# A change to a kernel

A Trainium2 kernel in raw Bass. Each change is traced through the code before it is run; then its result is given, and at the end why.

## The inputs

From the reference program:

~~~python
D_MODEL = 2048
BATCH = 1
SEQ = 512
DEPTH = 1
DEC_BATCH = 8
DEC_SEQ = 4
PAST_LEN = 1024
PAGE_SIZE = 128
N_HEADS = 8
HEAD_DK = 64
HEAD_DV = 2 * HEAD_DK
QK_COLS = N_HEADS * 2 * HEAD_DK
ATTN_WIDTH = N_HEADS * HEAD_DV
ROPE_DIMS = HEAD_DK // 4
ROPE_THETA = 500000.0
Q_BLOCK = 128
NEG_INF = -1e30
SSM_WIDTH = D_MODEL // 2
SSM_GROUP = 16
SSM_GROUPS = SSM_WIDTH // SSM_GROUP
SSM_STATE = 64
DT_MIN = 1e-3
DT_MAX = 1e-1
PEER_HEADS = 8
PEER_KEYS = 128
PEER_EXPERTS = PEER_KEYS * PEER_KEYS
PEER_DKEY = 256
PEER_TOPK = 16
PEER_BLOCK = 128
PLE_DIM = 256
RMS_EPS = 1e-6
V_END = 2 * QK_COLS + ATTN_WIDTH
U_END = V_END + SSM_WIDTH
IN_COLS = U_END + 2 * D_MODEL
kernel_name = 'diffattn_s5_peer_hybrid_step'
~~~

The reference program's inputs, by name, type and shape:

~~~text
x_prompt: float32 [1, 512, 2048]
x_sample: float32 [8, 4, 2048]
cache_k: float32 [1, 80, 128, 8, 128]
cache_v: float32 [1, 80, 128, 8, 128]
state_ssm_re: float32 [1, 8, 64, 64]
state_ssm_im: float32 [1, 8, 64, 64]
page_table: int32 [8, 8]
p_prompt: float32 [1, 1, 512, 256]
p_sample: float32 [1, 8, 4, 256]
g_mix: float32 [1, 2048]
w_in: float32 [1, 2048, 8192]
g_q: float32 [1, 2, 64]
g_k: float32 [1, 2, 64]
lambda_q: float32 [1, 2, 64]
lambda_k: float32 [1, 2, 64]
g_head: float32 [1, 128]
w_attn_up: float32 [1, 1024, 2048]
ssm_a_re: float32 [1, 64, 64]
ssm_a_im: float32 [1, 64, 64]
ssm_log_dt: float32 [1, 64]
ssm_b_re: float32 [1, 64, 64, 16]
ssm_b_im: float32 [1, 64, 64, 16]
ssm_c_re: float32 [1, 64, 16, 64]
ssm_c_im: float32 [1, 64, 16, 64]
ssm_d: float32 [1, 64, 16]
w_glu: float32 [1, 1024, 4096]
w_out: float32 [1, 2048, 2048]
g_ffn: float32 [1, 2048]
peer_w_query: float32 [1, 2048, 2048]
peer_sub_keys: float32 [1, 2, 128, 128]
peer_u: float32 [1, 16384, 2048]
peer_v: float32 [1, 16384, 2048]
g_ple: float32 [1, 2048]
w_ple: float32 [1, 256, 2048]
w_ple_gate: float32 [1, 2048, 2048]
~~~

## The kernel

This version passes the check below. Parts that the changes do not touch are left out, as marked.

~~~python
import math
from contextlib import ExitStack
import numpy as np
import concourse.bass as bass
from concourse import mybir
F32 = mybir.dt.float32
F32R = mybir.dt.float32r
U32 = mybir.dt.uint32
I32 = mybir.dt.int32
ACT = mybir.ActivationFunctionType
ALU = mybir.AluOpType
AX = mybir.AxisListType
ds = bass.ds
P = 128
D_MODEL = 2048
KT = D_MODEL // P
NP = 512
NB, NQ = 8, 4
NS = NB * NQ
TOK = NP + NS
HALF = TOK // 2
# ... lines 22 to 25 left out
NPG = 8
# ... lines 27 to 29 left out
ST = G // 2
CT = G * GC // P
LO, HI = 32, 16
PK = 128
TOPK = 16
NE = PK * PK
PLE = 256
EPS = 1e-6
# ... lines 38 to 47 stand in the diff
UNIT = 4
RING = 4
PI = float(np.pi)
TWO_PI_A = 6.28125
TWO_PI_B = float(2 * np.pi - 6.28125)
ROUND = 12582912.0
CONST_COLS = [("ident", 128), ("ones", 128), ("block_ones", 128), ("rot", 128), ("causal", 128), ("iota", 128),
              ("cos", TOK), ("sin", TOK), ("pair_sum", NS), ("sample_mask", NQ), ("map_one", 1), ("map_two", 1),
              ("iota16", 16), ("eps", 1), ("stack", NS)]
# ... lines 57 to 62 left out
def shape_constants():
# ... lines 64 to 67 left out
    put("ident", np.eye(P, dtype=np.float32))
# ... lines 69 to 92 left out
    rows = 32 * (h % 4) + 8 * (h // 4) + 4 * m + t
# ... lines 94 to 102 left out
    put("stack", np.tile(np.eye(NS, dtype=np.float32), (P // NS, 1)))
    put("eps", np.full((P, 1), EPS, np.float32))
    return c
class Space:
    def __init__(self, nc, tag):
        self.nc, self.tag, self.stack, self.sems_ = nc, tag, ExitStack(), []
# ... lines 109 to 115 left out
    def sb(self, name, shape, dt=F32):
        return self.stack.enter_context(self.nc.sbuf_tensor(f"{self.tag}_{name}", shape, dt))
    def ps(self, name, shape, dt=F32):
        return self.stack.enter_context(self.nc.psum_tensor(f"{self.tag}_{name}", shape, dt))
    def sem(self, name):
        self.sems_.append(self.nc.alloc_semaphore(f"{self.tag}_{name}"))
        return self.sems_[-1]
    def sems(self, name, n):
        return [self.sem(f"{name}{i}") for i in range(n)]
# ... lines 125 to 128 left out
        self.eng, self.sem, self.n, self.i, self.per, self.k = eng, sem, 0, 0, 0, 0
# ... lines 130 to 134 left out
    def did(self, ins):
        ins.then_inc(self.sem, 1)
        self.k += 1
        if not self.per:
            self.n, self.k = self.n + 1, 0
    def wait(self):
        self.eng.wait_ge(self.sem, self.i * self.per + (self.n + self.k))
    def step(self, ins):
        self.did(ins)
        self.wait()
# ... lines 145 to 153 left out
class Stream:
    def __init__(self, s):
# ... lines 156 to 158 left out
        self.landed = s.sems("w_landed", RING)
# ... lines 160 to 166 left out
    def split_hi(self, e, i, per, u, nk=UNIT):
# ... lines 168 to 170 left out
        e.activation(self.hi[:, s, 0:nk, :], self.raw[:, s, 0:nk, :], ACT.Copy).then_inc(self.hi_done, 1)
# ... lines 172 to 176 left out
    def multiply(self, e, i, per, u, acc, act, kt0, first, last, nk=UNIT, col=0, width=HALF, n=2):
        s = u % RING
        e.wait_ge(self.rest_done, i * per + (RING + u + 1))
        for k in range(nk):
            for w, a in ((self.hi, 0), (self.hi, 1), (self.rest, 0)):
                for h in range(n):
                    mm = e.matmul(acc[:, h, 0:width], w[:, s, k, :],
# ... lines 184 to 186 left out
        mm.then_inc(self.used, 1)
# ... lines 188 to 198 left out
class Norm:
# ... lines 200 to 228 left out
    def split(self, e):
# ... lines 230 to 232 left out
        with e.Fori(0, KT // 2) as i:
            for j in range(2):
                e.wait_ge(self.scaled_ready, i * 2 + (j + 1))
                e.activation(self.out[:, ds(i * 2 + j, 1), 0, :], self.scaled[:, j:j + 1, :],
                             ACT.Copy).then_inc(self.hi_ready, 1)
    def tensor(self, e):
        for k in range(KT):
            e.wait_ge(self.sq_ready, k + 1)
            for h in range(2):
                mm = e.matmul(self.total[:, h, 0:HALF], self.c("ones"), self.sq[:, k % 2, h * HALF:(h + 1) * HALF],
                              start=k == 0, stop=k == KT - 1)
            mm.then_inc(self.sq_used, 1)
# ... lines 245 to 263 left out
def stage_prepare(k):
    nc = k.nc
    with Space(nc, "prep") as s:
        xT = s.sb("xT", [P, KT, TOK])
        x_in = s.sems("x_in", KT)
# ... lines 269 to 272 left out
        def _(e):
            for t in range(KT):
                e.dma_start(xT[:, t, :], k.x_dram[:, t, :]).then_inc(x_in[t], 16)
# ... lines 276 to 290 left out
def stage_ssm_input(k):
    nc = k.nc
    with Space(nc, "ssmin") as s:
# ... lines 294 to 314 left out
        U = D_MODEL // P // UNIT
# ... lines 316 to 465 left out
        def _(e):
            w.credit_used(e)
            def turn(n):
                if n >= 2:
                    e.wait_ge(bb_free, n - 1)
                part, T8 = n // CT, n % CT
                tile = bb[:, part, T8 * 4:T8 * 4 + 4, :].rearrange("p t c -> p (t c)") if part < 2 else \
                    c_nat[:, part - 2, T8, :, :].rearrange("p r q -> p (r q)")
                e.transpose(pp[:, n % 2, 0:P], tile, k.c("ident")).then_inc(bb_turned, 1)
# ... lines 475 to 489 left out
def stage_scan(k):
    nc = k.nc
    with Space(nc, "scan") as s:
# ... lines 493 to 515 left out
        U = KT // UNIT
# ... lines 517 to 598 left out
        def _(e):
# ... lines 600 to 622 left out
            def body1(i, first=False, last=False):
                for q in range(4):
# ... lines 625 to 635 left out
                    if q == 1:
                        e.activation(d_stage[:], k.c("ident"), ACT.Copy,
                                     scale=k.ssm_d_col[:, ds(i, 1)]).then_inc(d_staged, 1)
# ... lines 639 to 656 left out
        def _(e):
            w.credit_used(e)
            e.sem_inc(y_done, 4)
            def drive(i, q):
                e.wait_ge(staged, i * 8 + (2 * q + 2))
                e.wait_ge(bu_free, i * 4 + (q + 1))
                for c in range(2):
                    mm = e.matmul(bu[q % 2][:, c, :], b_stage[q % 4][:, c, :],
                                  k.uT[:, ds(i + q // 4, 1), 0:NP].rearrange("p o n -> p (o n)"), start=True, stop=True)
                mm.then_inc(bu_ready, 1)
            def respond(i, q):
# ... lines 668 to 670 left out
                for c in range(2):
                    mm = e.matmul(y[:], c_stage[q][:, c, :], h[:, q % 2, c, :], start=q == 0 and c == 0, stop=False)
# ... lines 673 to 694 left out
def stage_scan_sample(k):
    nc = k.nc
    with Space(nc, "samp") as s:
# ... lines 698 to 705 left out
        rows = s.sb("rows", [P, 2, 2, P])
        h0 = s.sb("h0", [P, 2, ST, NB])
        x = s.sb("x", [P, 3, ST, NB])
        last = s.sb("last", [P, 2, 2, 4, ST])
        out_rows = s.sb("out_rows", [P, 2, 3, P])
        ys = s.sb("ys", [P, CT, NS])
        rows_in, zero_done, staged, bu_ready, bu_free = (s.sem(x_) for x_ in
# ... lines 713 to 776 left out
                    e.transpose(tp[:, n % 2, 0:P], rows[:, c, hf, :], k.c("ident")).then_inc(turned_sem, 1)
# ... lines 778 to 784 left out
                                    k.c("ident")).then_inc(turned_sem, 1)
                    else:
                        e.transpose(tp[0:ST, n % 2, 0:P], k.fin[:, c, :], k.c("ident")).then_inc(turned_sem, 1)
# ... lines 788 to 853 left out
def stage_attention_prompt(k):
    nc = k.nc
    with Space(nc, "att") as s:
# ... lines 857 to 863 left out
        turn = s.sb("turn", [P, TOK])
# ... lines 865 to 892 left out
        U = KT // UNIT
# ... lines 894 to 898 left out
        def heads(e, norm, both, last, chain=None, per=0, loop=True):
# ... lines 900 to 979 left out
        def _(e):
# ... lines 981 to 988 left out
            def squares(i, s, j, after_values=True):
# ... lines 990 to 993 left out
                for h in range(2):
                    mm = e.matmul(ss[:, h, 0:HALF], k.c("block_ones"), sq[:, h * HALF:(h + 1) * HALF],
                                  start=True, stop=True)
                mm.then_inc(ss_ready, 1)
            def rotate(i, s, j):
                e.wait_ge(normed_ready, at(i, s, 2, j + 1))
                for h in range(2):
                    mm = e.matmul(ss[:, h, 0:HALF], k.c("rot"), normed[:, h * HALF:(h + 1) * HALF],
# ... lines 1002 to 1018 left out
            def turn_weights(i, s, b):
# ... lines 1020 to 1023 left out
                for kb in range(b + 1):
                    mm = e.transpose(tw[:, kb, :], e_buf[:, b % 2, 0, kb * P:(kb + 1) * P], k.c("ident"))
                mm.then_inc(tw_ready, 1)
            def values(i, s, b):
# ... lines 1028 to 1030 left out
                for kb in range(b + 1):
                    mm = e.matmul(o[:, b * P:(b + 1) * P], v_rows[:, kb, :], wT[:, b % 2, kb, :],
# ... lines 1033 to 1164 left out
        def _(e):
# ... lines 1166 to 1178 left out
            def scale(i, s, j):
# ... lines 1180 to 1226 left out
def stage_attention_sample(k):
    nc = k.nc
    with Space(nc, "dec") as s:
# ... lines 1230 to 1240 left out
        O = s.ps("O", [P, 2, 512])
# ... lines 1242 to 1272 left out
        def _(e):
            def scores(n):
# ... lines 1275 to 1283 left out
                for last in range(2):
                    for j in range(4):
                        h, r = 4 * last + j, slice(32 * j, 32 * j + 32)
                        mm = e.matmul(fresh(n)[r, :], q_wide[:, b, h, :], k.qk_sample[:, 1, h, n * NQ:(n + 1) * NQ],
                                      start=last == 0, stop=last == 1)
                mm.then_inc(s_done, 1)
            def turn(n):
                e.wait_ge(o_copied, n + 1)
                for h in range(NH):
                    mm = e.matmul(weights(n)[:, h, :], o_rows[:, h * P:(h + 1) * P], k.c("stack"), start=True, stop=True)
                mm.then_inc(o_turned, 1)
            scores(0)
            for n in range(NB):
# ... lines 1297 to 1314 left out
                for a in range(2):
                    mm = e.matmul(O[0:NS, a, :], wT[0:NQ, NPG, :], v_new[:, b, a * 512:(a + 1) * 512],
# ... lines 1317 to 1372 left out
def stage_mix(k):
    nc = k.nc
    LAG = 4
    with Space(nc, "mix") as s:
# ... lines 1377 to 1391 left out
        gate_in = [s.sems(f"gate_in{g}", 2) for g in range(2)]
        gate_sig, gate_used = s.sems("gate_sig", 2), s.sems("gate_used", 2)
        part_read = s.sems("part_read", 3)
        sig_ready, mix_ready, mix_stored = s.sem("sig_ready"), s.sem("mix_ready"), s.sems("mix_stored", 2)
# ... lines 1396 to 1399 left out
        U = CT // UNIT
# ... lines 1401 to 1439 left out
        def _(e):
            w.credit_used(e)
            def square_sum(h):
# ... lines 1443 to 1445 left out
                for a in range(2):
                    mm = e.matmul(ss[:, a, 0:HALF], k.c("ones"), sq[:, h % 2, a * HALF:(a + 1) * HALF],
                                  start=True, stop=True)
                mm.then_inc(ss_ready, 1)
# ... lines 1450 to 1468 left out
        def _(e):
# ... lines 1470 to 1477 left out
            def head_hi(h):
                e.wait_ge(scaled_ready, h + 1)
                e.activation(k.att[:, h, 0, :], scaled[:, h % 2, :], ACT.Copy).then_inc(hi_ready, 1)
# ... lines 1481 to 1492 left out
            for t in range(CT):
                e.activation(ys[:, t, 0, :], y_raw[:, t, :], ACT.Copy).then_inc(y_hi, 1)
# ... lines 1495 to 1524 left out
        def _(e):
# ... lines 1526 to 1528 left out
            def scale(h):
# ... lines 1530 to 1548 left out
            def att_part(c):
# ... lines 1550 to 1558 left out
                e.tensor_tensor(mix[:, c % 2, :], a_part[:], kept(c), ALU.add).then_inc(mix_ready, 1)
# ... lines 1560 to 1575 left out
def stage_out(k):
    nc = k.nc
    with Space(nc, "wout") as s:
# ... lines 1579 to 1581 left out
        x_in, raw_in, hi_ready, rest_ready = s.sem("x_in"), s.sems("raw_in", 4), s.sem("hi_ready"), s.sem("rest_ready")
        acc_free = s.sem("acc_free")
        block = s.block()
        U = KT // UNIT
        PER = 2 * U
        @block.sync
        def _(e):
# ... lines 1589 to 1595 left out
            e.dma_start(k.xT[:], k.x_dram).then_inc(x_in, 16)
# ... lines 1597 to 1608 left out
        def _(e):
            for t in range(KT):
                e.wait_ge(raw_in[t % 4], 16 * (t // 4 + 1))
                e.activation(k.act[:, t, 0, :], raw[:, t % 4, :], ACT.Copy).then_inc(hi_ready, 1)
# ... lines 1613 to 1633 left out
        def _(e):
# ... lines 1635 to 1640 left out
            with e.Fori(0, KT // 2) as i:
                for a in range(2):
                    w.wait_used(e, i, PER, (a + 1) * U)
                    x = k.xT[:, ds(i * 2 + a, 1), :].rearrange("p o (a n) -> p (o a) n", a=2)
                    e.tensor_tensor(x, x, acc[a][:, :, 0:HALF], ALU.add).then_inc(acc_free, 1)
# ... lines 1646 to 1661 left out
class Area:
    def __init__(self, tensor):
        self.tensor, self.at = tensor, 0
    def take(self, *shape, dt=F32):
        n = math.prod(shape)
        flat = self.tensor[:, self.at:self.at + n]
        self.at += n
        assert self.at <= self.tensor.shape[1], self.at
        if dt is not F32:
            flat = flat.bitcast(dt)
        names = "abcd"[:len(shape)]
        sizes = dict(zip(names[1:], shape[1:]))
        return flat.rearrange(f"p ({' '.join(names)}) -> p {' '.join(names)}", **sizes) if len(shape) > 1 else flat
def stage_route_hidden(k):
    nc = k.nc
    with Space(nc, "rt") as s:
        w = Stream(s)
        U = KT // UNIT
        T_A, T_B, T_C = NH, 17, 2 * (DTOK // CH)
        T_D = PK - T_A - T_B - T_C
        FIRST_B, FIRST_C, FIRST_D = T_A, T_A + T_B, T_A + T_B + T_C
# ... lines 1683 to 1685 left out
        space = s.sb("space", [P, 14336])
        hid = s.sb("hid", [P, 2, DTOK])
        tables = s.sb("tables", [P, 3, TOK])
        keysT = s.sb("keysT", [P, 2, P])
        ranks = Area(space)
        idx_all = ranks.take(TB, NH, 2 * TOPK)
        best_all = ranks.take(TB, NH, TOPK)
        at_all = ranks.take(TB, NH, TOPK, dt=U32)
        after = ranks.at
        q = ranks.take(2, TOK)
        scores = ranks.take(TB, P)
        rest = ranks.take(TB, 2 * P)
        val = ranks.take(TB, 2, TOPK)
        cand = ranks.take(TB, TOPK, TOPK)
        idx = ranks.take(TB, 2, TOPK, dt=U32)
        best = ranks.take(TB, TOPK)
        at = ranks.take(TB, TOPK, dt=U32)
        sq, scaled, deviation, rstd = ranks.take(2, TOK), ranks.take(2, TOK), ranks.take(TOK), ranks.take(TOK)
        picks = Area(space)
        picks.at = after
        half = picks.take(2, TB * HK, dt=U32)
        half_f = picks.take(2, TB * HK)
# ... lines 1708 to 1722 stand in the diff
        q_acc, sc = mid[:, 0:2], mid[:, 2:4]
        norm = Norm(s, k.xT, k.g_ffn[0], k.act, k.c, end, (sq, deviation, rstd, scaled))
# ... lines 1725 to 1727 left out
        stored = s.sems("stored", 2)
        rank_chain, pick_chain = s.sem("rank_chain"), s.sem("pick_chain")
        shifted, exp_done, rows_done, turned_sem, kept, ids_ready = (
            s.sem(x) for x in ("shifted", "exp_done", "rows_done", "turned", "kept", "ids_ready"))
# ... lines 1732 to 1738 stand in the diff
        def slot_uses(t):
            if t < T_A:
# ... lines 1741 to 1743 left out
        def _(e):
            e.dma_start(keysT[:], k.keys_T).then_inc(keys_in, 16)
            norm.load(e)
            with e.Fori(0, T_A) as i:
# ... lines 1748 to 1756 left out
            with e.Fori(0, (PK - T_A) // 2) as i:
# ... lines 1758 to 1760 left out
        def _(e):
# ... lines 1762 to 1764 left out
            for t in range(FIRST_B, FIRST_D):
                for u in range(U):
                    w.split_rest(e, 0, 0, base(t) + u)
            e.wait_ge(ids_ready, 1)
            e.wait_ge(ps_ready, 2 * BT // Q + NCH * GROUPS)
# ... lines 1770 to 1784 stand in the diff
            e.sem_inc(acc_free, 1)
            e.sem_inc(stored[0], 16)
            e.sem_inc(stored[1], 16)
            e.sem_inc(ps_free, 2)
            e.sem_inc(gates_stored[0], 16)
            e.sem_inc(gates_stored[1], 16)
            def finish(i, t, per_i, units, slot, uses, uses_per_i):
                e.wait_ge(w.used, units)
                e.wait_ge(stored[slot], i * (16 * uses_per_i) + 16 * (uses + 1))
                e.activation(hid[:, slot, :], acc[:, slot, 0:DW], ACT.Copy).then_inc(copied, 1)
# ... lines 1795 to 1798 left out
            def query_out(i, a):
                e.wait_ge(w.used, i * PER_A + (RING + (4, 10)[a]))
                e.wait_ge(q_used, i * 2 + (a + 1))
                e.activation(halves(q[:, a, :]), q_acc[:, :, 0:HALF], ACT.Copy).then_inc(q_ready, 1)
# ... lines 1803 to 1818 left out
            with e.Fori(1, T_A) as i:
# ... lines 1820 to 1822 left out
            for t in range(FIRST_B, FIRST_C):
# ... lines 1824 to 1826 left out
                        single(t - 1)
                if t == FIRST_B + 6:
# ... lines 1829 to 1834 stand in the diff
                e.wait_ge(gates_stored[c], i * 16 + 16)
                for b in range(CH // BT):
                    for u in range(2):
                        w.split_hi(e, i, 4 * U, base(FIRST_C) + c * 2 * U + 2 * b + 2 + u)
                    for g in range(2):
                        n = c * GROUPS + 2 * b + g
                        e.wait_ge(ps_ready, i * (2 * GROUPS) + (n + 1 + 2 * BT // Q))
                        e.activation(out[:, c, :, (2 * b + g) * Q:(2 * b + g + 1) * Q].rearrange("p j n -> p n j"),
                                     end[:, g, :].rearrange("p (a n) -> p a n", a=Q), ACT.Copy).then_inc(ps_free, 1)
                    if b % 2:
                        t = FIRST_C + 2 * c + b // 2
                        finish(i, t, 4, i * (4 * U) + (base(t + 1) + RING), b // 2, slot_uses(t), 2)
                e.wait_ge(ps_free, i * (2 * GROUPS) + (c * GROUPS + GROUPS + 2))
                e.dma_start(k.gate_dram[ds(i * 2 + c, 1)].rearrange("o p j n -> (o p) j n"),
                            out[:, c]).then_inc(gates_stored[c], 16)
# ... lines 1850 to 1856 stand in the diff
                    if u % U == U - 1:
                        t = FIRST_D + u // U
                        finish(i, t, 2, i * (2 * U) + (base(t + 1) + RING), u // U, slot_uses(t), 1)
            for u in range(2):
                w.split_hi(e, 0, 0, base(PK - 1) + u + 2)
# ... lines 1862 to 1869 stand in the diff
            e.sem_inc(q_used, 2)
            e.sem_inc(ps_ready, 2 * BT // Q)
            norm.tensor(e)
            e.wait_ge(keys_in, 16)
            def score(i, a):
                e.wait_ge(q_ready, i * 2 + (a + 1))
                e.wait_ge(sc_free, i * 2 + (a + 1))
                for b in range(TB):
                    n = P if b < 4 else NS
                    mm = e.matmul(sc[0:n, b // 4, (b % 4) * P:(b % 4 + 1) * P], q[:, a, b * P:b * P + n], keysT[:, a, :],
                                  start=True, stop=True)
                mm.then_inc(q_used, 1)
# ... lines 1882 to 1887 left out
            def part(i, per, u0, slot, units):
                for u in units:
                    w.multiply(e, i, per, u0 + u, acc[:, slot:slot + 1], k.act, u * UNIT, u == 0, u == U - 1,
                               col=D0, width=DW, n=1)
# ... lines 1892 to 1903 left out
            def turn_table(t):
                if t:
                    e.wait_ge(kept, t)
                for b in range(TB):
                    n = P if b < 4 else NS
                    mm = e.transpose(end[:, b // 4, (b % 4) * P:(b % 4) * P + n], rows[0:n, t, b, :], k.c("ident")[0:n, 0:n])
                mm.then_inc(turned_sem, 1)
            for t in range(FIRST_B, FIRST_C):
                if t == FIRST_C - 1:
# ... lines 1913 to 1915 left out
                    for j in range(KT):
                        mm = e.transpose(mid[:, j // 4, (j % 4) * P:(j % 4 + 1) * P], xn[:, j, :], k.c("ident"))
                    mm.then_inc(xn_turned, 1)
# ... lines 1919 to 1926 left out
            def chunk(i, c):
                for b in range(CH // BT):
                    if b % 2 == 0:
                        e.wait_ge(acc_free, i * 4 + (FIRST_C + 2 * c + b // 2))
                    part(i, 4 * U, base(FIRST_C) + c * 2 * U + b // 2 * U, b // 2, (2 * (b % 2), 2 * (b % 2) + 1))
                    e.wait_ge(A_ready, i * (2 * CH // BT) + (c * (CH // BT) + b + 1))
                    for g in range(2):
                        e.wait_ge(ps_free, i * (2 * GROUPS) + (c * GROUPS + 2 * b + g + 1))
                        for t in range(Q):
                            mm = e.matmul(end[:, g, t * P:(t + 1) * P], A[:, b % 2, g * Q + t, :], B[:, b % 2, g * Q + t, :],
                                          start=True, stop=True)
                        mm.then_inc(ps_ready, 1)
# ... lines 1939 to 1949 stand in the diff
        def _(e):
            ch = Chain(e, rank_chain)
# ... lines 1952 to 1957 left out
            blocks = [(slice(0, P if b < 4 else NS), b) for b in range(TB)]
# ... lines 1959 to 1995 left out
            e.tensor_tensor(xn[:], k.act[:, :, 0, 0:P].bitcast(F32), k.act[:, :, 1, 0:P].bitcast(F32),
                            ALU.add).then_inc(xn_ready, 1)
# ... lines 1998 to 2007 left out
            match = mid[:].rearrange("p a n -> p (a n)").rearrange("p (n r) -> p n r", r=TOPK)
            ranks16 = end[:, 0, 0:TOPK]
            ch.step(e.tensor_copy(ranks16, k.c("iota16")))
            for n in range(2 * TB):
                b, m = n // 2, n % 2
                ch.step(e.tensor_tensor(match, wide(half_f[:, m, b * HK:(b + 1) * HK], TOPK), turned(ranks16, HK),
                                        ALU.is_equal))
                by_rank = match.rearrange("p (h k) r -> p h k r", h=NH)
                ch.step(e.tensor_tensor(by_rank, by_rank, idx_all[:, b, :, m * TOPK:(m + 1) * TOPK].unsqueeze(2)
                                        .broadcast_to([P, NH, TOPK, TOPK]), ALU.mult))
                ch.step(e.tensor_reduce(rows[:, m, b, :], match, AX.X, ALU.add))
            e.wait_ge(exp_done, 1)
            ch.step(e.tensor_reduce(e_sum[:], rows[:, 2].rearrange("p b (h k) -> p b h k", h=NH), AX.X, ALU.add))
            ch.step(e.reciprocal(e_sum[:], e_sum[:]))
            for b in range(TB):
# ... lines 2023 to 2032 stand in the diff
                ch.did(e.tensor_copy(tables[:, t, 0:NP], end[:, 0, :]))
                ch.did(e.tensor_copy(tables[:, t, NP:TOK], end[:, 1, 0:NS]))
                ch.wait()
                e.sem_inc(kept, 1)
            e.wait_ge(xn_turned, 1)
            def batch(i, b, per):
                e.wait_ge(ps_ready, i * (per * BT // Q) + (b + 1) * (BT // Q))
                n0 = i * (per * BT) + (D0 + b * BT)
                e.tensor_tensor(B[:, b % 2], turned(k.c("iota"), BT), wide(tables[:, 1, ds(n0, BT)], P), ALU.is_equal)
                for t in range(BT):
                    n = i * (per * BT) + (D0 + b * BT + t)
                    ins = e.tensor_scalar(A[:, b % 2, t, :], k.c("iota"), tables[:, 0, ds(n, 1)],
                                          tables[:, 2, ds(n, 1)], ALU.is_equal, ALU.mult)
                ins.then_inc(A_ready, 1)
# ... lines 2047 to 2061 stand in the diff
    CK = VW // P
# ... lines 2063 to 2070 stand in the diff
        gate = s.sb("gate", [P, 2, DTOK // CH, GR, CH])
        hid = s.sb("hid", [P, 2, GR, DTOK])
        wt = s.sb("wt", [P, 2, GR, 2, DTOK], F32R)
        row_ps = s.ps("row_ps", [P, D_MODEL])
        y_ps = s.ps("y_ps", [P, 2, 512])
        act_ps = s.ps("act_ps", [P, 2, 512])
        rows_in, row_done, row_gelu, row_ready = s.sems("rows_in", ROWS), s.sem("row_done"), s.sem("row_gelu"), s.sem("row_ready")
        row_out_done, row_turned, row_added = s.sem("row_out_done"), s.sem("row_turned"), s.sem("row_added")
        v_in, tiles_in = s.sems("v_in", 2), s.sems("tiles_in", 2)
        v_hi, v_rest = s.sem("v_hi"), s.sem("v_rest")
        gelu_done, gated, w_hi, w_rest = s.sem("gelu_done"), s.sem("gated"), s.sem("w_hi"), s.sem("w_rest")
        y_ready, y_added = s.sem("y_ready"), s.sem("y_added")
# ... lines 2083 to 2094 stand in the diff
                e.wait_ge(w_rest, at(i, g, GR, GR))
                e.dma_start(hid[:, g % 2], k.hid_dram[:, ds((i * 2 + g) * GR, GR), :]).then_inc(tiles_in[g % 2], 16)
                e.dma_start(gate[:, g % 2], k.gate_dram[:, :, ds((i * 2 + g) * GR, GR), :].rearrange("c p j n -> p c j n")
                            ).then_inc(tiles_in[g % 2], 16)
            def part(i, g, more, ahead):
                for c in range(NC):
                    e.wait_ge(v_rest, at(i, g, NC, c + 1))
                    e.dma_start(v_raw[:, c % 2], k.peer_vp[ds(i * 2 + g, 1), c].rearrange("o p j n -> (o p) j n")
                                ).then_inc(v_in[c % 2], 16)
                    if c == 2 and ahead:
                        load_tiles(i, g + 2)
            load_tiles(0, 0)
            load_tiles(0, 1)
            groups(e, part)
# ... lines 2109 to 2129 stand in the diff
                        for j in range(GR):
                            for a, b in ((0, 0), (0, 1), (1, 0)):
                                mm = e.matmul(y_ps[:, t % 2, 0:DW], v[:, c % 2, a, j, t * P:(t + 1) * P],
                                              wt[:, g % 2, j, b, :], start=j == 0 and a == 0 and b == 0,
# ... lines 2134 to 2147 stand in the diff
                if j == 0:
                    e.wait_ge(tiles_in[g % 2], i * 32 + 32 * (g // 2 + 1))
                e.wait_ge(w_rest, at(i, g, GR, j + 2 * GR - 1))
                e.activation(act_ps[:, j % 2, 0:DW], hid[:, g % 2, j, :], ACT.Gelu_apprx_tanh).then_inc(gelu_done, 1)
            def weight_hi(i, g, j):
                e.wait_ge(gated, at(i, g, GR, j + 1))
                e.activation(wt[:, g % 2, j, 0, :], act_ps[:, j % 2, 0:DW], ACT.Copy).then_inc(w_hi, 1)
            def part(i, g, more, ahead):
                for c in range(NC):
                    e.wait_ge(v_in[c % 2], at(i, g, 16 * NC // 2, 16 * (c // 2 + 1)))
                    e.wait_ge(y_ready, at(i, g, KT, c * CK + CK))
                    e.activation(v[:, c % 2, 0], v_raw[:, c % 2], ACT.Copy).then_inc(v_hi, 1)
                    if more:
                        for j in range(c // 2 * 2, c // 2 * 2 + 2):
                            if c % 2 == 0:
                                gelu(i, g + 1, j)
                            else:
                                weight_hi(i, g + 1, j)
            e.activation(row_act[:], k.row_dot[:], ACT.Gelu_apprx_tanh).then_inc(row_gelu, 1)
# ... lines 2167 to 2174 stand in the diff
            e.sem_inc(w_rest, 2 * GR)
            e.sem_inc(y_added, 2)
            def product(g, j):
# ... lines 2178 to 2180 left out
                x = act_ps[:, j % 2, 0:DW].rearrange("p (c n) -> p c n", n=CH)
                e.tensor_tensor(x, x, gate[:, g % 2, :, j, :], ALU.mult).then_inc(gated, 1)
            def weight_rest(g, j):
                e.wait_ge(w_hi, g * GR + j + 1)
                e.tensor_tensor(wt[:, g % 2, j, 1, :], act_ps[:, j % 2, 0:DW], wt[:, g % 2, j, 0, :].bitcast(F32),
# ... lines 2186 to 2193 stand in the diff
                                           in1=row_ps[:], op0=ALU.mult, op1=ALU.add).then_inc(row_done, 1)
            def part(g):
                for c in range(NC):
                    if g < NG - 1:
                        for j in range(c // 2 * 2, c // 2 * 2 + 2):
                            (weight_rest if c % 2 else product)(g + 1, j)
                    for t in range(CK):
# ... lines 2201 to 2207 stand in the diff
            e.wait_ge(row_gelu, 1)
            e.tensor_tensor(row_w[:], row_act[:], k.row_gate[:], ALU.mult).then_inc(row_ready, 1)
# ... lines 2210 to 2220 stand in the diff
        w = Stream(s)
        pT = s.sb("pT", [P, 2, TOK])
        ps_ = s.sb("ps", [P, 2, 2, TOK], F32R)
        sig = s.sb("sig", [P, TOK])
        part = s.sb("part", [P, TOK])
# ... lines 2226 to 2230 left out
        stored = s.sems("stored", 2)
        chain_sem = s.sem("chain")
        block = s.block()
        U = KT // UNIT
# ... lines 2235 to 2254 left out
        def _(e):
            e.wait_ge(p_in, 16)
            e.activation(ps_[:, :, 0, :], pT[:], ACT.Copy).then_inc(p_hi, 1)
# ... lines 2258 to 2303 left out
        def _(e):
# ... lines 2305 to 2309 left out
            with e.Fori(0, N) as i:
                ch.begin(i, BC)
                for a in range(BC):
# ... lines 2313 to 2317 left out
                    e.tensor_tensor(x3[:, a % 2, :], part[:], k.xT[:, ds(i * BC + a, 1), :].rearrange("p o n -> p (o n)"),
                                    ALU.add).then_inc(x3_ready, 1)
# ... lines 2320 to 2322 left out
    def c(self, name):
        a, w = CONST_AT[name]
        return self.const[:, a:a + w]
def build(nc, ins, outs, stages=99):
# ... lines 2327 to 2362 left out
    k.peer_u = ins["peer_u"]
    k.peer_v = ins["peer_v"]
# ... lines 2365 to 2371 left out
    with Space(nc, "all") as s:
        k.const = s.sb("const", [P, CONST_W])
        with Space(nc, "heads") as s2:
# ... lines 2375 to 2379 left out
            with Space(nc, "in") as s1:
                k.act = s1.sb("act", [P, KT, 2, TOK], F32R)
                stage_prepare(k)
                with Space(nc, "ssm") as s3:
# ... lines 2384 to 2387 left out
                    k.BT = s3.sb("BT", [P, 2, CT, P])
# ... lines 2389 to 2400 left out
            with Space(nc, "pages") as s3:
                k.K_ = s3.sb("K", [P, 2, NPG, NH * P])
                k.V_ = s3.sb("V", [P, 2, NPG, NH * P])
                k.k_in, k.v_in = s3.sems("k_in", 2), s3.sems("v_in", 2)
                stage_attention_sample(k)
            k.att = s2.sb("att", [P, NH, 2, TOK], F32R)
            if stages < 6: return k
            stage_mix(k)
# ... lines 2409 to 2417 stand in the diff
                if stages < 8: return k
                stage_route_hidden(k)
# ... lines 2420 to 2422 left out
            with Space(nc, "last") as s8:
# ... lines 2424 to 2433 left out
def laid_out(x):
# ... lines 2435 to 2437 left out
    def turned_rows(prompt, sample, kt):
        rows = np.concatenate([prompt.reshape(NP, kt * P), sample.reshape(NS, kt * P)], axis=0)
# ... lines 2440 to 2470 left out
~~~

## The check

Each version is built for the chip and then run in the instruction-level simulator with its race detector on. The run must end, and the outputs must be finite and agree with the reference within bounds. A version can fail by a data race, a semaphore race, a deadlock, NaN or inf, wrong values, a read of memory that it has not written, or a refusal by the build. The simulator fills memory that was never written with NaN and refuses most reads of bytes that still belong to an earlier tile.

## Change 1, to the kernel above

~~~diff
--- before.py
+++ after.py
@@ -38,10 +38,14 @@
 LAM_INIT = 0.2
 NEG = -1e30
 TB = 5
-D0, DN, DW = P, 1, TOK - P
-DTOK = DN * DW
+EX = 32
+D0 = P + EX
+DW = TOK - D0
+DTOK = DW
 HK = NH * TOPK
-ROWS = 3
+XK = HK * EX // P
+NR = HK + XK
+ROWS = 4
 CH, BT, Q = 32, 8, 4
 GR = 4
 VW = 512
@@ -1708,15 +1712,19 @@
         rows = picks.take(3, TB, HK)
         e_sum = picks.take(TB, NH)
         xn = picks.take(KT, P)
-        pick_id = picks.take(HK)
+        pick_id = picks.take(2, HK)
         gates = Area(space)
         out = gates.take(2, PK, CH)
-        row_at = gates.at
         A = gates.take(2, BT, P)
         B = gates.take(2, BT, P)
-        gathered = Area(space)
-        gathered.at = row_at
-        row = gathered.take(ROWS, D_MODEL)
+        spot = space[:].rearrange("p (r n) -> p r n", n=D_MODEL)
+        xn2 = spot[:, 4, :].rearrange("p (j n) -> p j n", j=KT)
+        SPOTS = (5, 6, 0, 1, 2, 3)
+        IN_OUT = 2
+        more_id = s.sb("more_id", [EX, HK], U32)
+        more_gate = s.sb("more_gate", [EX, HK])
+        def row(n):
+            return spot[:, SPOTS[n % len(SPOTS)], :]
         acc = s.ps("acc", [P, 2, 512])
         mid = s.ps("mid", [P, 4, 512])
         end = s.ps("end", [P, 2, 512])
@@ -1732,7 +1740,8 @@
         xn_ready, xn_turned = s.sem("xn_ready"), s.sem("xn_turned")
         A_ready, ps_ready, ps_free = s.sem("A_ready"), s.sem("ps_ready"), s.sem("ps_free")
         gates_stored = s.sems("gates_stored", 2)
-        rows_in, row_dot = s.sems("rows_in", ROWS), s.sem("row_dot")
+        rows_in, row_dot = s.sems("rows_in", len(SPOTS)), s.sem("row_dot")
+        more_in, xn2_ready = s.sem("more_in"), s.sem("xn2_ready")
         block = s.block()
         NCH = DTOK // CH
         GROUPS = 2 * (CH // BT)
@@ -1770,15 +1779,20 @@
             n = 0
             for t in range(FIRST_D, PK):
                 for u in range(U):
-                    if n < HK and n * (T_D - 1) * U < HK * ((t - FIRST_D) * U + u + 1):
-                        if n >= ROWS:
-                            e.wait_ge(row_dot, n - ROWS + 1)
-                        e.indirect_dma_start(row[:, n % ROWS, :], None, k.peer_u,
+                    if n < NR and n * (T_D - 1) * U < NR * ((t - FIRST_D) * U + u + 1):
+                        if n >= len(SPOTS):
+                            e.wait_ge(row_dot, n - len(SPOTS) + 1)
+                        if n == IN_OUT:
+                            for a in range(2):
+                                e.wait_ge(gates_stored[a], 16 * (NCH // 2 + 1))
+                        if n == HK:
+                            e.wait_ge(more_in, 2 * 16 * (P // EX))
+                        e.indirect_dma_start(row(n), None, k.peer_u,
                                              bass.IndirectOffsetOnAxis(ap=k.row_id[:, n:n + 1], axis=0)
-                                             ).then_inc(rows_in[n % ROWS], 16)
+                                             ).then_inc(rows_in[n % len(SPOTS)], 16)
                         n += 1
                     w.split_rest(e, 0, 0, base(t) + u)
-            assert n == HK
+            assert n == NR
         @block.scalar
         def _(e):
             e.sem_inc(q_acc_free, 1)
@@ -1829,6 +1843,11 @@
                     e.wait_ge(shifted, 1)
                     e.activation(rows[:, 2], rows[:, 2], ACT.Exp).then_inc(exp_done, 1)
             single(FIRST_C - 1)
+            e.wait_ge(ids_ready, 1)
+            for g in range(P // EX):
+                r, c = slice(g * EX, (g + 1) * EX), slice(g * XK, (g + 1) * XK)
+                e.dma_start(k.row_id[r, HK:NR], more_id[:, c]).then_inc(more_in, 16)
+                e.dma_start(k.row_gate[r, HK:NR], more_gate[:, c]).then_inc(more_in, 16)
             for u in range(2):
                 w.split_hi(e, 0, 0, base(FIRST_C) + u)
             def chunk(i, c):
@@ -1850,7 +1869,6 @@
             with e.Fori(0, NCH // 2) as i:
                 chunk(i, 0)
                 chunk(i, 1)
-            chunk(NCH // 2, 0)
             with e.Fori(0, (T_D - 1) // 2) as i:
                 for u in range(2 * U):
                     w.split_hi(e, i, 2 * U, base(FIRST_D) + u + 2)
@@ -1862,8 +1880,8 @@
             single(PK - 1)
             for a in range(2):
                 e.wait_ge(stored[a], 16 * (slot_uses(PK - 1 - a) + 2))
-            e.wait_ge(gates_stored[0], 16 * (NCH // 2 + 2))
-            e.wait_ge(gates_stored[1], 16 * (NCH // 2 + 1))
+            for a in range(2):
+                e.wait_ge(gates_stored[a], 16 * (NCH // 2 + 1))
         @block.tensor
         def _(e):
             w.credit_used(e)
@@ -1939,11 +1957,20 @@
             with e.Fori(0, NCH // 2) as i:
                 chunk(i, 0)
                 chunk(i, 1)
-            chunk(NCH // 2, 0)
-            with e.Fori(0, (T_D - 1) // 2) as i:
+            def pair(i):
                 for j in range(2):
                     e.wait_ge(acc_free, i * 2 + (FIRST_D + j))
                     part(i, 2 * U, base(FIRST_D) + j * U, j, range(U))
+            TURN = -(-HK * (T_D - 1) // NR // 2)
+            with e.Fori(0, TURN) as i:
+                pair(i)
+            e.wait_ge(xn2_ready, 1)
+            e.wait_ge(row_dot, HK)
+            for j in range(KT):
+                mm = e.transpose(mid[:, j // 4, (j % 4) * P:(j % 4 + 1) * P], xn2[:, j, :], k.c("ident"))
+            mm.then_inc(xn_turned, 1)
+            with e.Fori(TURN, (T_D - 1) // 2) as i:
+                pair(i)
             e.wait_ge(acc_free, PK - 1)
             part(0, 0, base(PK - 1), 0, range(U))
         @block.vector
@@ -2023,10 +2050,12 @@
                 g = rows[:, 2, b, :].rearrange("p (h k) -> p h k", h=NH)
                 ch.step(e.tensor_tensor(g, g, wide(e_sum[:, b, :], TOPK), ALU.mult))
             e.sem_inc(rows_done, 1)
-            ch.did(e.tensor_copy(k.row_gate[:], rows[:, 2, 0, :]))
-            ch.step(e.tensor_scalar(pick_id[:], rows[:, 0, 0, :], float(PK), None, ALU.mult))
-            ch.step(e.tensor_tensor(pick_id[:], pick_id[:], rows[:, 1, 0, :], ALU.add))
-            ch.step(e.tensor_copy(k.row_id[:], pick_id[:]))
+            ch.did(e.tensor_copy(k.row_gate[:, 0:HK], rows[:, 2, 0, :]))
+            ch.did(e.tensor_copy(more_gate[:], rows[0:EX, 2, 1, :]))
+            ch.step(e.tensor_scalar(pick_id[:], rows[:, 0, 0:2, :], float(PK), None, ALU.mult))
+            ch.step(e.tensor_tensor(pick_id[:], pick_id[:], rows[:, 1, 0:2, :], ALU.add))
+            ch.did(e.tensor_copy(k.row_id[:, 0:HK], pick_id[:, 0, :]))
+            ch.step(e.tensor_copy(more_id[:], pick_id[0:EX, 1, :]))
             e.sem_inc(ids_ready, 1)
             for t in range(3):
                 e.wait_ge(turned_sem, t + 1)
@@ -2047,15 +2076,18 @@
             with e.Fori(0, NCH) as i:
                 for b in range(CH // BT):
                     batch(i, b, CH // BT)
-            for t in range(HK):
-                e.wait_ge(rows_in[t % ROWS], 16 * (t // ROWS + 1))
-                e.tensor_tensor_reduce(out=row[:, t % ROWS, :], in0=row[:, t % ROWS, :],
-                                       in1=mid[:].rearrange("p a n -> p (a n)"), scale=1.0,
+            e.wait_ge(ps_ready, 2 * BT // Q + NCH * GROUPS)
+            more = [k.act[:, :, a, P:P + EX].bitcast(F32).unsqueeze(2).broadcast_to([P, KT, P // EX, EX])
+                    for a in range(2)]
+            e.tensor_tensor(xn2.rearrange("p j (g n) -> p j g n", n=EX), more[0], more[1], ALU.add).then_inc(xn2_ready, 1)
+            for t in range(NR):
+                if t == HK:
+                    e.wait_ge(xn_turned, 2)
+                e.wait_ge(rows_in[t % len(SPOTS)], 16 * (t // len(SPOTS) + 1))
+                e.tensor_tensor_reduce(out=row(t), in0=row(t), in1=mid[:].rearrange("p a n -> p (a n)"), scale=1.0,
                                        scalar=0.0, op0=ALU.mult, op1=ALU.add,
                                        accum_out=k.row_dot[:, t:t + 1]).then_inc(row_dot, 1)
-            e.wait_ge(row_dot, HK)
-def halves_d(ap):
-    return ap.rearrange("p (a n) -> p a n", a=DN)
+            e.wait_ge(row_dot, NR)
 def stage_values(k):
     nc = k.nc
     NG = PK // GR
@@ -2063,8 +2095,8 @@
     NC = KT // CK
     with Space(nc, "val") as s:
         rows = s.sb("rows", [P, ROWS, D_MODEL])
-        row_act = s.sb("row_act", [P, HK])
-        row_w = s.sb("row_w", [P, HK])
+        row_act = s.sb("row_act", [P, NR])
+        row_w = s.sb("row_w", [P, NR])
         row_out = s.sb("row_out", [P, D_MODEL])
         v_raw = s.sb("v_raw", [P, 2, GR, VW])
         v = s.sb("v", [P, 2, 2, GR, VW], F32R)
@@ -2083,12 +2115,23 @@
         block = s.block()
         def at(i, g, per, plus):
             return i * (2 * per) + (g * per + plus)
-        def groups(e, part):
-            with e.Fori(0, NG // 2 - 1) as i:
+        TURN = NG * HK // NR // 2 + 1
+        FIRST = 2 * TURN * NC
+        def groups(e, part, between=lambda: None):
+            with e.Fori(0, TURN) as i:
+                part(i, 0, True, True)
+                part(i, 1, True, True)
+            between()
+            with e.Fori(TURN, NG // 2 - 1) as i:
                 part(i, 0, True, True)
                 part(i, 1, True, True)
             part(NG // 2 - 1, 0, True, False)
             part(NG // 2 - 1, 1, False, False)
+        def rows_of(t):
+            if t < FIRST:
+                return range(-(-t * HK // FIRST), -(-(t + 1) * HK // FIRST))
+            last = NG * NC - FIRST
+            return range(HK - (-(t - FIRST) * XK // last), HK - (-(t + 1 - FIRST) * XK // last))
         @block.sync
         def _(e):
             def load_tiles(i, g):
@@ -2109,21 +2152,32 @@
         @block.gpsimd
         def _(e):
             e.sem_inc(v_rest, 2)
-            for t in range(HK):
-                if t >= ROWS:
-                    e.wait_ge(row_done, t - ROWS + 1)
-                e.indirect_dma_start(rows[:, t % ROWS, :], None, k.peer_v,
-                                     bass.IndirectOffsetOnAxis(ap=k.row_id[:, t:t + 1], axis=0)
-                                     ).then_inc(rows_in[t % ROWS], 16)
+            for t in range(NG * NC):
+                for n in rows_of(t):
+                    if n >= ROWS:
+                        e.wait_ge(row_done, n - ROWS + 1)
+                    e.indirect_dma_start(rows[:, n % ROWS, :], None, k.peer_v,
+                                         bass.IndirectOffsetOnAxis(ap=k.row_id[:, n:n + 1], axis=0)
+                                         ).then_inc(rows_in[n % ROWS], 16)
                 e.wait_ge(v_hi, t + 1)
                 e.tensor_tensor(v[:, t % 2, 1], v_raw[:, t % 2], v[:, t % 2, 0].bitcast(F32),
                                 ALU.subtract).then_inc(v_rest, 1)
         @block.tensor
         def _(e):
             e.sem_inc(y_ready, 2 * CK)
+            def turn(a):
+                if a >= 2:
+                    e.wait_ge(row_added, a - 1)
+                for t in range(4 * a, 4 * a + 4):
+                    mm = e.transpose(act_ps[:, a % 2, (t % 4) * P:(t % 4 + 1) * P], row_out[:, t * P:(t + 1) * P],
+                                     k.c("ident"))
+                mm.then_inc(row_turned, 1)
             def part(i, g, more, ahead):
                 e.wait_ge(w_rest, at(i, g, GR, 3 * GR))
                 for c in range(NC):
+                    if not more and c in (1, 3):
+                        turn(c - 1)
+                        turn(c)
                     e.wait_ge(v_rest, at(i, g, NC, c + 3))
                     for t in range(CK):
                         e.wait_ge(y_added, at(i, g, KT, c * CK + t + 1))
@@ -2134,14 +2188,12 @@
                                               stop=j == GR - 1 and a == 1)
                         mm.then_inc(y_ready, 1)
             groups(e, part)
-            e.wait_ge(row_out_done, 1)
+            e.wait_ge(row_out_done, 2)
+            e.wait_ge(row_added, 4)
             for t in range(KT):
-                if t in (8, 12):
-                    e.wait_ge(row_added, t // 4 - 1)
-                mm = e.transpose(act_ps[:, t // 4 % 2, (t % 4) * P:(t % 4 + 1) * P], row_out[:, t * P:(t + 1) * P],
-                                 k.c("ident"))
-                if t % 4 == 3:
-                    mm.then_inc(row_turned, 1)
+                mm = e.matmul(act_ps[:, 0, t * EX:(t + 1) * EX], row_out[:, t * P:(t + 1) * P], k.c("stack"),
+                              start=True, stop=True)
+            mm.then_inc(row_turned, 1)
         @block.scalar
         def _(e):
             def gelu(i, g, j):
@@ -2167,8 +2219,12 @@
             for j in range(GR):
                 gelu(0, 0, j)
                 weight_hi(0, 0, j)
-            groups(e, part)
-            e.wait_ge(row_done, HK)
+            def keep_rows():
+                e.wait_ge(row_done, HK)
+                e.activation(row_out[:], row_ps[:], ACT.Copy).then_inc(row_out_done, 1)
+            groups(e, part, keep_rows)
+            e.wait_ge(row_done, NR)
+            e.wait_ge(row_turned, 4)
             e.activation(row_out[:], row_ps[:], ACT.Copy).then_inc(row_out_done, 1)
         @block.vector
         def _(e):
@@ -2186,8 +2242,11 @@
                                 ALU.subtract).then_inc(w_rest, 1)
             def row(t):
                 e.wait_ge(rows_in[t % ROWS], 16 * (t // ROWS + 1))
-                if t == 0:
-                    e.tensor_scalar(row_ps[:], rows[:, t, :], row_w[:, t:t + 1], None, ALU.mult).then_inc(row_done, 1)
+                if t == HK:
+                    e.wait_ge(row_out_done, 1)
+                if t in (0, HK):
+                    e.tensor_scalar(row_ps[:], rows[:, t % ROWS, :], row_w[:, t:t + 1], None,
+                                    ALU.mult).then_inc(row_done, 1)
                 else:
                     e.wait_ge(row_done, t)
                     e.scalar_tensor_tensor(out=row_ps[:], in0=rows[:, t % ROWS, :], scalar=row_w[:, t:t + 1],
@@ -2201,7 +2260,14 @@
                         e.wait_ge(y_ready, g * KT + c * CK + t + 1 + 2 * CK)
                         x = k.xT[:, c * CK + t, D0:D0 + DW]
                         e.tensor_tensor(x, x, y_ps[:, t % 2, 0:DW], ALU.add).then_inc(y_added, 1)
-                    row(g * NC + c)
+                    for n in rows_of(g * NC + c):
+                        row(n)
+                    if g == NG - 1 and c in (0, 2):
+                        for a in range(c, c + 2):
+                            e.wait_ge(row_turned, a + 1)
+                            x = k.xT[:, 4 * a:4 * a + 4, 0:P]
+                            e.tensor_tensor(x, x, act_ps[:, a % 2, :].rearrange("p (a n) -> p a n", a=4),
+                                            ALU.add).then_inc(row_added, 1)
             for j in range(GR):
                 product(0, j)
                 weight_rest(0, j)
@@ -2210,11 +2276,9 @@
             e.wait_ge(row_ready, 1)
             for g in range(NG):
                 part(g)
-            for t in range(KT // 4):
-                e.wait_ge(row_turned, t + 1)
-                x = k.xT[:, 4 * t:4 * t + 4, 0:P]
-                e.tensor_tensor(x, x, act_ps[:, t % 2, :].rearrange("p (a n) -> p a n", a=4),
-                                ALU.add).then_inc(row_added, 1)
+            e.wait_ge(row_turned, 5)
+            x = k.xT[:, :, P:P + EX]
+            e.tensor_tensor(x, x, act_ps[:, 0, :].rearrange("p (a n) -> p a n", n=EX), ALU.add).then_inc(row_added, 1)
 def stage_ple(k):
     nc = k.nc
     with Space(nc, "ple") as s:
@@ -2409,9 +2473,9 @@
         if stages < 7: return k
         with Space(nc, "out") as s4:
             k.xT = s4.sb("xT", [P, KT, TOK])
-            k.row_id = s4.sb("row_id", [P, HK], U32)
-            k.row_gate = s4.sb("row_gate", [P, HK])
-            k.row_dot = s4.sb("row_dot", [P, HK])
+            k.row_id = s4.sb("row_id", [P, NR], U32)
+            k.row_gate = s4.sb("row_gate", [P, NR])
+            k.row_dot = s4.sb("row_dot", [P, NR])
             with Space(nc, "xn") as s5:
                 k.act = s5.sb("act", [P, KT, 2, TOK], F32R)
                 stage_out(k)
~~~

### Trace

1. Hunks in order.
- Constants: D0=160, DW=DTOK=384, XK=32, NR=160, ROWS=4.
- Route tiles: `spot` views `space` as 7 rows of 2048; `xn2` is row 4; gathers use `SPOTS`; `more_id` and `more_gate` are new.
- Semaphores: `rows_in` becomes 6; `more_in` and `xn2_ready` are added.
- GpSimd: 160 gathers with new waits.
- Scalar: eight small DMAs; the odd chunk is dropped.
- Tensor: `pair` loop split at `TURN`, with a second transpose into `mid`.
- Vector: ids for two token blocks, then `xn2` and 160 dots.
- Values: `TURN`, `FIRST`, `rows_of`, `turn`, `keep_rows`, a final matmul with `stack`, and row tiles widened.

2. Derived counts. NCH=384/32=12, even, so removing `chunk(NCH // 2, 0)` leaves nothing undone. T_C=24, T_D=128-8-17-24=79, FIRST_C=25, FIRST_D=49. The chunk loop covers tiles 25 to 48, and 39 pairs cover 49 to 126, leaving tile 127 for the tail. Odd tiles still use slot 0, so parity is kept. `ps_ready` ends at 4+12*8=100, equal to `2 * BT // Q + NCH * GROUPS`. `gates_stored` ends at 16+6*16=112, equal to `16 * (NCH // 2 + 1)`.

3. Does a gather overwrite live bytes in `space`? `out` takes 2*128*32=8192 elements, which is rows 0-3; A is row 4 and B row 5. Row 6 starts at 12288, above both `ranks` (about 10592) and `picks` (ending near 9384). Gather 0 goes to row 5 after GpSimd waits for `ps_ready` 100, so the last matmul reading B is complete. Gather 2 goes to row 0 after both `gates_stored` reach 112, and gathers 3-5 come after that same wait on the queue. Reuse waits `row_dot, n - len(SPOTS) + 1`. Row 4 is in no spot; vector writes `xn2` there only after its own wait for 100, which covers A.

4. Is `xn2` right and legal? `k.act[:, :, a, P:P + EX]` is [128,16,32], broadcast to [128,16,4,32]: three free dimensions, as `by_rank` already uses. Each j holds tokens 128-159 four times, so the transpose puts token 128+n on partition 32g+n. `more_id[:, c]` with c = 32g..32g+31 goes to `row_id[r, HK:NR]` on partitions 32g..: the same token, and each group gets a quarter of its 128 picks. The layouts agree.

5. Who writes the extra ids before use? Vector's `ch.step(e.tensor_copy(more_id...` waits for every counted instruction, `more_gate` included, before `sem_inc(ids_ready, 1)`. Scalar waits for it, then issues 8 DMAs totalling 128; GpSimd at n=128 waits `2 * 16 * (P // EX)`=128, every full increment. Scalar's new wait cannot close a cycle through the printed lines: what vector needs from scalar before that point, `exp_done`, is issued earlier.

6. Can the tensor pause deadlock? `TURN`: -9984//160=-63, //2=-32, so 32 pairs, 256 units. Gather 127 is issued when 127*312 < 160m, at m=248, before unit index 247 is split; that is inside the 256. Vector then reaches `row_dot` 128 without `xn_turned` 2. Beyond that, gather 134 waits `row_dot` 129, which does need the turn; it falls at m=262, after 261 splits, so tensor has its 256 units. Gather 159 falls at m=311 of 316, satisfying the assert. `mid` is rewritten only after `row_dot` HK, so old reads are complete, and vector t=128 waits `xn_turned` 2.

7. Space. Route, in bytes: const 7772, xT 34816, act 69632, row tiles 1920, space 57344, hid 3072, tables 6528, keysT 1024, more tiles 1024. If the Stream's three rings are 8192 each, that adds 24576, for 207708 of about 212,800, leaving about 5,100. Lines 1683-1685 and some build tiles are left out, so the total cannot be completed; growth is 1024+384-256=1152. Values grows by 8192 for `rows`, less 4096 from gate, hid and wt, plus 256 for `row_act`/`row_w` and 384 for the three row tiles. Its printed sum is about 185 KB, well clear.

8. Values, row schedule. NG=32, NC=4; TURN=25//2+1=13, FIRST=104. `rows_of` gives 0..127 over steps 0-103: step 0 has rows 0,1, step 101 row 125, step 103 row 127. Step 104 starts 128,129 and step 127 ends at 159. Can GpSimd stall on `row_done, n - ROWS + 1`? Doubles are at least three steps apart, so row n-4 belongs to step t-3 or earlier, and vector finishes that step using `v_rest` values already posted. No cycle arises.

9. `keep_rows`. Scalar stops after its step 103 until `row_done` 128. Vector step 103 needs `w_hi` from scalar step 103 and `y_ready` from tensor step 103, which needs GpSimd's step 103 and `v_hi` 104; all precede the stop. Vector row 128 waits `row_out_done` 1 before overwriting `row_ps`, and row 129 waits `row_done` 129. Both directions are held.

10. Does `turn` read `row_out` unguarded? It has no direct `row_out_done` wait. Tensor at g=31 has waited `w_rest` for 3*GR, posted by vector's `weight_rest(31, ...)`, which is issued after vector's `row_out_done` 1 wait at step 104. That orders the read transitively. The same `w_rest` wait covers the final group's use of `act_ps`, and no gelu runs for g=32.

11. Turn handshake. At c=1, `turn(0)` and `turn(1)` precede the `v_rest` wait, so vector at c=0 receives `row_turned` 1 and 2. At c=3, `turn(2)` and `turn(3)` wait `row_added` 1 and 2, posted at c=0. Each rewrites a bank only after its earlier read completed. Vector performs its four y additions before waiting, so tensor can finish c=0 and c=2.

12. Tail. Scalar waits `row_done` 160 and `row_turned` 4, so no transpose still reads `row_out`; tensor waits `row_out_done` 2 and `row_added` 4. Sixteen outputs of 32 fp32 columns fill one 2 KiB bank. Each has `start=True`; the Trainium skill says that clears bits, not data, and no output accumulates, so earlier columns survive. `stack` sums the four partition groups, and vector adds [128,16,32] to columns 128-159 after `row_turned` 5.

13. Removed names. `DN`, `halves_d`, `row_at` and `gathered` have no remaining use in printed lines; DRAM shapes for `hid_dram` and `gate_dram` are left out. The `row_dot` end wait became NR.

14. Weighing. No printed line yields a fault. The riskiest new access is `turn` reading `row_out` without its own wait, closed by `e.wait_ge(w_rest, at(i, g, GR, 3 * GR))` behind vector's `e.wait_ge(row_out_done, 1)`. The remaining doubt is route-stage space and unseen shape lines. The forecast is that the version passes.

Verdict before the run: it passes the check (chance of passing: 80 in 100).

### Result

The version passed the check.

## Why change 1 passed

A near version deadlocked:

~~~text
DeadlockException: Deadlock detected!
simulate(): machine quiescent with 29 timeline(s) still parked — deadlock:
  core 0 I-17137: parked on SemWait { wait: SyncWait { sync_type: semaphore, id: 145, ant_name: Some("rt_row_dot"), wait_mode: sem_ge_imm, wait_value: Some(129), wait_reg: None }, receive_overhead_ns: 8 }
  core 0 I-18224: parked on SemWait { wait: SyncWait { sync_type: semaphore, id: 101, ant_name: Some("rt_w_landed1"), wait_mode: sem_ge_reg, wait_value: None, wait_reg: Some("Activation_tmp_18215") }, receive_overhead_ns: 4 }
[cut]
~~~

From that version to this one:

~~~diff
--- before.py
+++ after.py
@@ -1962,5 +1962,5 @@
                     e.wait_ge(acc_free, i * 2 + (FIRST_D + j))
                     part(i, 2 * U, base(FIRST_D) + j * U, j, range(U))
-            TURN = -(-HK * (T_D - 1) // NR // 2) + 1
+            TURN = -(-HK * (T_D - 1) // NR // 2)
             with e.Fori(0, TURN) as i:
                 pair(i)
~~~

The narrowest point is where the tensor engine leaves its pair loop to transpose `xn2`. Vector's dot 128 waits for `xn_turned` 2. GpSimd issues gathers on the same queue as the `split_rest` calls that feed the matmuls, and gather 134 waits `row_dot, n - len(SPOTS) + 1` = 129. It falls where 134*312 < 160*m, m = 262, so only 261 section units are split before it blocks.

`TURN = -(-HK * (T_D - 1) // NR // 2)` gives 32 pairs, 256 units, all split before that gather. Gather 127 falls at m = 248, so `row_dot` can also reach 128. Tensor then turns `xn2` and the chain moves on.

The near version's `+ 1` makes 33 pairs, 264 units. Tensor needs three units past the 261 while GpSimd waits for dot 128, vector for the turn, and tensor for the splits. The message's `rt_row_dot` wait for 129 fits gather 134, likely on GpSimd, since no engine is named. The Activation-register wait on `rt_w_landed1` is likely scalar starved behind the stalled weight ring; the rest of the list is cut.

The deciding rule comes from the code: tensor must reach the turn before the queue that feeds tensor blocks on the turn's result.

The trace in hindsight. The forecast was right. Step 6 decided it: it found gather 134 at m=262 "after 261 splits" and set that against 256 units, exactly the margin that the near version breaks with 264. The recount agrees on 32 pairs, gather 127 at m=248, gather 159 at m=311, `FIRST`=104 and 207708 bytes. Step 7 rested on guessed ring sizes, and steps 5 and 13 partly on left-out lines; the pass settles the space and shape doubts for the build and simulator. Step 14 named `turn` reading `row_out` as the riskiest access, which is closed as it says, but the tighter margin was step 6's `TURN`. The pass settles nothing about a chip (not run).

To carry over. When a change pauses one engine mid-stream for a result that another queue must help produce, count the last unit that queue supplies before its own slot-reuse wait blocks, and check that the pause point needs no more than that.
